# A change to a kernel

A Trainium2 kernel in raw Bass. Each change is traced through the code before it is run; then its result is given, and at the end why.

## The inputs

From the reference program:

~~~python
D_MODEL = 1024
BATCH = 1
SEQ = 256
DEPTH = 1
A_HEADS = 8
A_HEAD_DIM = 64
A_WIDTH = A_HEADS * A_HEAD_DIM
MOBA_BLOCK = 256
MOBA_TOPK = 3
MOBA_Q_CHUNK = 32
B_HEADS = 8
B_NOPE = 64
B_ROPE = 32
B_V = 64
B_WIDTH = B_HEADS * B_V
Q_LORA = 256
KV_LORA = 128
MLA_Q_BLOCK = 128
PEER_HEADS = 8
PEER_NKEYS = 128
PEER_EXPERTS = PEER_NKEYS * PEER_NKEYS
PEER_HALF = 128
PEER_QDIM = 2 * PEER_HALF
PEER_TOPK = 16
PEER_TOKEN_CHUNK = 128
ROPE_THETA = 10000.0
RMS_EPS = 1e-6
IN_WIDTHS = (A_WIDTH, A_WIDTH, A_WIDTH, Q_LORA, KV_LORA, B_ROPE, D_MODEL, D_MODEL)
IN_TOTAL = 3 * A_WIDTH + Q_LORA + KV_LORA + B_ROPE + 2 * D_MODEL
DEPTH_2 = 2
PLE_DIM = 256
N_EVEN = (DEPTH_2 + 1) // 2
N_ODD = DEPTH_2 // 2
A_WIDTH_2 = D_MODEL // 2
A_GROUPS = 4
A_GROUP_DIM = A_WIDTH_2 // A_GROUPS
A_CHUNK = 128
B_HEADS_2 = 4
B_HEAD_DIM = (D_MODEL // 2) // B_HEADS_2
B_WIDTH_2 = B_HEADS_2 * B_HEAD_DIM
B_CONV = 4
B_CHUNK = 64
C_HEADS = 8
C_HEAD_DIM = D_MODEL // (2 * C_HEADS)
Q_BLOCK = 128
def setup_inputs(seed=0):
    out = dict(first_inputs(seed))
    for name, value in second_inputs(seed + 1).items():
        if name != "x":
            out[name + "_2"] = value
    return out
def setup_inputs(seed=0):
    import zlib
    import numpy as np
    out = dict(_drawn_inputs(seed))
    spreads = {}
    factors = {'mix_norm_g': 7.725,
     'q_norm_g': 8.0,
     'kv_norm_g': 8.0,
     'ffn_norm_g': 26.08,
     'gmlp_v_gain_2': 3.643,
     'gdn_a_log_2': 3.092,
     'attn_q_gain_2': 2.991,
     'attn_k_gain_2': 3.301,
     'diff_lambda_2': 5.582,
     'ln_ple_2': 5.002}
    for name, (base, spread) in spreads.items():
        noise = np.random.default_rng([zlib.crc32(name.encode()), seed]).standard_normal(out[name].shape)
        drawn = base * np.exp(spread * noise) if base else spread * noise
        out[name] = __import__('jax').numpy.asarray(drawn.astype(out[name].dtype))
    for name, factor in factors.items():
        out[name] = (out[name] * factor).astype(out[name].dtype)
    return out
~~~

## The kernel

This version passes the check below. Parts that the changes do not touch are left out, as marked.

~~~python
from contextlib import ExitStack
import math
import numpy as np
import concourse.bass as bass
from concourse import mybir
F32 = mybir.dt.float32
F32R = mybir.dt.float32r
BF16 = mybir.dt.bfloat16
FP16 = mybir.dt.float16
U32 = mybir.dt.uint32
I32 = mybir.dt.int32
ACT = mybir.ActivationFunctionType
ALU = mybir.AluOpType
AX_X = mybir.AxisListType.X
P = 128
# ... lines 16 to 26 left out
PE_H, NKEYS, TOPK = 8, 128, 16
# ... lines 28 to 31 left out
GATE = 2.0 ** 15
TURN = [6.28125, 0.00193500518798828125, 2 * math.pi - 6.28125 - 0.00193500518798828125]
D_FF = 4 * D
PLE = 256
LAM_INIT = 0.8 - 0.6 * math.exp(-0.3)
RING = 4
AHEAD = 3
# ... lines 39 to 62 left out
def chunk_plan():
    plan, first = [], {}
    def rows(name, src, blocks, c0, width):
        first[name] = len(plan)
        plan.extend((src, "row", k, c0, width) for k in blocks)
    def cols(name, src, blocks):
        first[name] = len(plan)
# ... lines 70 to 88 left out
    for layer in range(2):
        if layer:
# ... lines 91 to 95 left out
            first["out_o"] = len(plan)
            plan.extend(("w_out_o", "pair", b, 512 * n, D) for n, b in OUT_ORDER)
        first[f"mlp{layer}"] = len(plan)
        for f in range(D_FF // P + 1):
            if f < D_FF // P:
                plan.append((f"w_mlp1_{layer}", "col", f, 0, D))
# ... lines 102 to 105 left out
    return plan, first
PLAN, FIRST = chunk_plan()
GROUPS = ["qk", "vc", "ga", "qup", "kvup", "br_a", "br_b", "wout", "v", "zba", "uv", "out_e",
          "mlp0", "gate0", "ple0", "q1", "k1", "mlp1", "gate1", "ple1"]
U0, V0 = FIRST["u"], FIRST["v"]
HALF = NKEYS // 2
QUAD = 4
BETWEEN = 2180
# ... lines 114 to 119 stand in the diff
LOOPS.update({FIRST[f"mlp{n}"] + MLP_SKIP: MLP_ROUNDS for n in range(2)})
SOLVE = [
    ("a", "kbT", "kT", -1), ("aT", "kT", "kbT", -1),
    ("N2", "N1T", "N1", 1), ("N2T", "N1", "N1T", 1),
    ("Y+", "YT", "N2", 2), ("YT+", "N2", "YT", 2),
# ... lines 125 to 141 left out
    for name, count in signals:
# ... lines 143 to 173 left out
def program(nc, ins, out):
    ctx = ExitStack()
    with ctx:
        base = -(-nc.sbuf_base // 32) * 32
        def at(name, offset, shape, dtype=F32):
            return nc.alloc_sbuf_tensor_at(name, shape, dtype, offset=base + offset)
        sems = {}
        def sem(name):
            name = SHARED.get(name, (name, 0))[0]
            if name not in sems:
                sems[name] = ctx.enter_context(nc.semaphore(name))
            return sems[name]
        def upto(name, value):
            return value + SHARED.get(name, (name, 0))[1]
        KB = 1024
        BIG, HT, MISC = 48 * KB, 176 * KB, 192 * KB
        w_raw = at("w_raw", 0, [P, RING, 1024])
        w_hi = at("w_hi", 16 * KB, [P, RING, 1024], F32R)
        w_lo = at("w_lo", 32 * KB, [P, RING, 1024], F32R)
# ... lines 193 to 247 left out
        def big(name, kb, shape, dtype=F32):
            assert kb * KB + 4 * int(np.prod(shape[1:])) <= 128 * KB, name
            return at(name, BIG + int(kb * KB), shape, dtype)
# ... lines 251 to 275 left out
        sums = big("sums", 119.625, [P, 16, 2])
# ... lines 277 to 279 left out
        act_e = big("act_e", 0, [P, NKEYS, SEQ])
        QPT = big("QPT", 64, [P, 16, SEQ])
        KST = big("KST", 80, [P, 16, NKEYS])
        SC = big("SC", 88, [P, NT, 16, NKEYS])
# ... lines 284 to 290 left out
        tk_pf = big("tk_pf", 115, [P, 2, NT, PE_H, TOPK])
        tk_c = big("tk_c", 117, [P, 256])
        tk_sel = big("tk_sel", 118, [P, 2, NT, PE_H, TOPK])
        tk_e = big("tk_e", 96, [P, PE_H, TOPK, TOPK])
        W_hi = at("W_hi", HT, [P, 4, SEQ], F32R)
# ... lines 296 to 301 stand in the diff
        RB = big("RB", 119, [P, SEQ])
        QKVF = big("QKVF", 9, [P, 12, SEQ])
        UV = big("UV", 21, [P, NT, D])
        Z = big("Z", 29, [P, NT, 512])
        Qt = big("Qt", 33, [P, NT, G_H, P])
# ... lines 307 to 362 left out
        acc = [ctx.enter_context(nc.psum_tensor(f"acc{i}", [P, 512], F32)) for i in range(4)]
        col = [ctx.enter_context(nc.psum_tensor(f"col{i}", [P, 512], F32)) for i in range(2)]
        mb = [ctx.enter_context(nc.psum_tensor(f"mb{i}", [P, 512], F32)) for i in range(2)]
# ... lines 366 to 428 left out
        def used(eng, j, i=0):
            eng.wait_ge(sem(f"used{j % RING}"), upto(f"used{j % RING}", j // RING + i + 1))
        @block.sync
        def _(sp):
            sp.dma_start(X[:, 0, :], x_dram[:, 0, :]).then_inc(sem("x0_in"), 16)
            sp.dma_start(cols[:, :], ins["cols"]).then_inc(sem("cols_in"), 16)
            def load(j, src=None, i=0):
                s = j % RING
                use = j // RING + i
                if j >= RING:
                    sp.wait_ge(sem(f"hi{s}"), upto(f"hi{s}", use))
                    sp.wait_ge(sem(f"lo{s}"), upto(f"lo{s}", use))
                width = PLAN[j][4]
                dst = w_raw[:, s, 0:width]
                if PLAN[j][1] == "pair":
                    dst = dst.rearrange("p (k c) -> p k c", k=2)
                sp.dma_start(dst, src_of(j) if src is None else src).then_inc(sem(f"raw{s}"), 16)
            j = 0
            while j < len(PLAN):
                if j == RING:
                    sp.dma_start(pos_i[:, :], ins["positions"]).then_inc(sem("pos_in"), 16)
                    sp.dma_start(rows_f[:, :], ins["freqs"].to_broadcast([P, N_FREQ])).then_inc(
                        sem("freq_in"), 16)
                if j == FIRST["query"] + 5:
                    sp.wait_ge(sem("ev_wout"), upto("ev_wout", 4))
                    sp.dma_start(KST[:, :, :], ins["sub_keys"]).then_inc(sem("keys_in"), 16)
                if j == FIRST["query"] + 8:
                    sp.wait_ge(sem("ev_wout"), upto("ev_wout", 4))
# ... lines 457 to 476 stand in the diff
                j += 1
            for b in range(4):
                t, c = b // 2, slice((b % 2) * 512, (b % 2 + 1) * 512)
                sp.wait_ge(sem("x_ple1"), upto("x_ple1", b + 1))
                sp.dma_start(out_dram[:, t, c], X[:, t, c]).then_inc(sem("stored"), 16)
            sp.wait_ge(sem("stored"), 64)
            sp.wait_ge(sem("x_spilled"), 16)
        @block.tensor
        def _(pe):
            mm = nc.tensor.matmul
            def hi_in(j, i=0):
                pe.wait_ge(sem(f"hi{j % RING}"), upto(f"hi{j % RING}", j // RING + i + 1))
            def lo_in(j, i=0):
                pe.wait_ge(sem(f"lo{j % RING}"), upto(f"lo{j % RING}", j // RING + i + 1))
            def chunk_in(j, i=0):
                hi_in(j, i)
                lo_in(j, i)
            def row_chunk(j, i, hi, lo, first, last, freed=None, second_half=None, order=range(NT),
# ... lines 495 to 514 left out
                m.then_inc(sem(f"used{s}"), 1)
            def row_group(g, freed, hi=None, lo=None, blocks=None, norm=None, before=None,
                          stream=None, last_by_half=False, **chunk):
                j0 = FIRST[g]
                hi = hi or (lambda k: lambda t: hT_hi[:, k, t * P:(t + 1) * P])
                lo = lo or (lambda k: lambda t: hT_lo[:, k, t * P:(t + 1) * P])
                count = last_of[g] - j0 + 1
# ... lines 522 to 531 left out
            def col_chunk(j, i, bank, norm=None, hi=hT_hi, lo=hT_lo):
# ... lines 533 to 543 left out
                m.then_inc(sem(f"used{s}"), 1)
# ... lines 545 to 598 left out
            def scores(u):
# ... lines 600 to 605 left out
                mm(col[u % 2][:, P:3 * P], q[:, P:2 * P], k, start=True, stop=True).then_inc(
                    sem("scores"), 1)
            def causal_fills(u, probs, done, freed):
# ... lines 609 to 613 left out
                m.then_inc(sem(done), 1)
            def values(u, pt, v, o, done):
                mm(o(0), pt[:, 0:P], v(0), start=True, stop=True)
                mm(o(1), pt[:, P:2 * P], v(0), start=True, stop=False)
                mm(o(1), pt[:, 2 * P:3 * P], v(1), start=False, stop=True).then_inc(sem(done), 1)
# ... lines 619 to 641 left out
            def y_map(br, b, bank, done):
# ... lines 643 to 648 left out
                m.then_inc(sem(done), 1)
            def gate_b(u):
# ... lines 651 to 667 left out
                if kk:
                    m.then_inc(sem(f"used{s}"), 1)
# ... lines 670 to 727 left out
            for n in range(16):
# ... lines 729 to 737 left out
                col_chunk(FIRST["query"] + n, 0, n % 2, norm=T_QUERY if n == 0 else None,
                          hi=hq_hi, lo=hq_lo)
                if n in (5, 8, 12):
                    key_scores((5, 8, 12).index(n))
            def u_chunk(q, r):
                n = r * 4 + q
                if not (isinstance(n, int) and n < 2):
                    pe.wait_ge(sem("u_sum"), n - 1)
                slot = (U0 + q) % RING
                chunk_in(U0 + q, r)
                wh = w_hi[:, slot, :].rearrange("p (k n) -> p k n", k=KD)
                wl = w_lo[:, slot, :].rearrange("p (k n) -> p k n", k=KD)
                both = col[q % 2][:, :].rearrange("p (a s) -> p a s", a=2)
# ... lines 751 to 755 left out
                m.then_inc(sem(f"used{slot}"), 1)
            def gates(s):
                pe.wait_ge(sem("hot"), s + 1)
                if s >= 2:
                    pe.wait_ge(sem("gated"), s - 1)
                for t in range(QUAD):
                    o = mb[s % 2][:, t * P:(t + 1) * P]
# ... lines 763 to 770 stand in the diff
                    pe.wait_ge(sem("W_lo"), n + 1)
                    row_chunk(V0 + q, r, lambda t: hi[:, q, t * P:(t + 1) * P],
                              lambda t: lo[:, q, t * P:(t + 1) * P],
                              first and q == 0, last and q == 3,
                              second_half=(lambda: pe.wait_ge(sem("u_gated"), STEPS))
                              if first and q == 0 else None)
# ... lines 777 to 783 left out
            with pe.Fori(1, LOOPED // 4) as r:
# ... lines 785 to 794 left out
                u_chunk(n % 4, n // 4)
            pe.wait_ge(sem("pk_E"), upto("pk_E", 2))
            for s in range(0, STEPS, 2):
                gates(s)
                gates(s + 1)
# ... lines 800 to 808 stand in the diff
            pe.wait_ge(sem("r_diag"), 1)
            for t in range(NT):
                m = mm(mb[0][:, t * P:(t + 1) * P], ones[:, :], RD[:, t, :], start=True, stop=True)
            m.then_inc(sem("r_row"), 1)
            for n in range(12):
# ... lines 814 to 816 left out
            def token_major():
# ... lines 818 to 822 left out
                for t in range(NT):
                    mm(col[t][:, 0:G_H], masks[:, 2, :], stat[:, 16 + 4 * t:20 + 4 * t], start=True,
# ... lines 825 to 848 left out
            def uv_half(k, t):
# ... lines 850 to 853 left out
                for n, (a, b) in enumerate(splits_of(j)):
                    o, end = acc[2 * t + n][:, 0:b - a], k == KD - 1
# ... lines 856 to 860 left out
                if t:
                    m.then_inc(sem(f"used{s}"), 1)
# ... lines 863 to 883 left out
            def out_half(k, t):
# ... lines 885 to 888 left out
                for n, (a, b) in enumerate(splits_of(j)):
                    o, end = acc[2 * t + n][:, 0:b - a], k == KD - 1
# ... lines 891 to 895 left out
                if t:
                    m.then_inc(sem(f"used{s}"), 1)
# ... lines 898 to 1021 left out
            def gated_projection(layer):
# ... lines 1023 to 1029 left out
                for b in range(4):
                    t, c = b // 2, slice((b % 2) * 512, (b % 2 + 1) * 512)
                    pe.wait_ge(sem(f"ev_gate{layer}"), upto(f"ev_gate{layer}", b + 1))
                    for k in range(PLE // P):
                        s, r, end = (j0 + k) % RING, slice(t * P, (t + 1) * P), k == PLE // P - 1
# ... lines 1035 to 1169 left out
        def _(act):
            f = nc.scalar.activation
            counts = {}
            def then(ins, name):
                counts[name] = counts.get(name, 0) + 1
                ins.then_inc(sem(name), 1)
                act.wait_ge(sem(name), upto(name, counts[name]))
            def split(j, i=0):
                s = j % RING
                act.wait_ge(sem(f"raw{s}"), upto(f"raw{s}", (j // RING + 1 + i) * 16))
                if j >= RING:
                    used(act, j - RING, i)
                w = PLAN[j][4] if j < len(PLAN) else D
                f(w_hi[:, s, 0:w], w_raw[:, s, 0:w], ACT.Copy).then_inc(sem(f"hi{s}"), 1)
            done = [0]
# ... lines 1185 to 1195 left out
            def turned(turn, dst=hT_hi, behind=()):
                for k in range(KD):
                    if k % 2 == 0:
                        act.wait_ge(sem("xnT"), 4 * (turn - (turn > T_EXPERTS)) + k // 2 + 1)
                    f(dst[:, k, :], banks_of(turn)[k // 2][:, (k % 2) * SEQ:(k % 2 + 1) * SEQ],
                      ACT.Copy, scale=gain_of(turn, k)).then_inc(sem("hT_hi"), 1)
# ... lines 1202 to 1211 left out
            halves = lambda m: lambda t, n: m[:, t, n * 512:(n + 1) * 512]
            def stream_hi(name, fills=range(4)):
                for b in fills:
                    act.wait_ge(sem(name + "_T"), upto(name + "_T", b + 1))
                    f(hT_hi[:, 2 * b:2 * b + 2, :].rearrange("p k s -> p (k s)"), mb[b % 2][:, :],
                      ACT.Copy).then_inc(sem(name + "_H"), 1)
# ... lines 1218 to 1245 left out
            for b in range(4):
                act.wait_ge(sem("qa_T"), upto("qa_T", b + 1))
                f(QTA[:, 2 * b:2 * b + 2, :].rearrange("p a s -> p (a s)"), mb[b % 2][:, :],
                  ACT.Copy, scale=-A_DH ** -0.5 if b < 2 else 1.0).then_inc(sem("qa_E"), 1)
# ... lines 1250 to 1254 left out
            def copy_probs(u, dst, full, free, n, signal):
# ... lines 1256 to 1258 left out
                f(dst[:, n % 2, :], mb[n % 2][:, 0:3 * P], ACT.Copy).then_inc(sem(signal), 1)
# ... lines 1260 to 1267 left out
            for u in range(A_H + B_H):
# ... lines 1269 to 1271 left out
                f(Pr[:, u % 2, 0:P], Sm[:, u % 2, 0:P], ACT.Exp, bias=mx[:, u, 0:1], scale=-1.0,
                  accum_out=sums[:, u, 0:1]).then_inc(sem("exp0"), 1)
                f(Pr[:, u % 2, P:3 * P], Sm[:, u % 2, P:3 * P], ACT.Exp, bias=mx[:, u, 1:2],
                  scale=-1.0, accum_out=sums[:, u, 1:2]).then_inc(sem("exp"), 1)
                if u == 1:
                    for n in range(2):
# ... lines 1278 to 1280 left out
                        f(VB[:, 1, 4 * n:4 * n + 4, :], kv[:, :, B_NOPE:], ACT.Copy).then_inc(
# ... lines 1282 to 1290 left out
                if 12 <= u <= 13:
                    b = u - 12
                    act.wait_ge(sem("yA_T"), b + 1)
                    f(yA_hi[:, 2 * b:2 * b + 2, :].rearrange("p k s -> p (k s)"), mb[(u + 1) % 2][:, :],
                      ACT.Copy).then_inc(sem("yA_H"), 1)
# ... lines 1296 to 1308 left out
            def key_scores(b):
                for t in range(NT):
                    act.wait_ge(sem("scT"), 2 * b + t + 1)
                    f(SC[:, t, 4 * b:4 * b + 4, :].rearrange("p a n -> p (a n)"), mb[t][:, :],
                      ACT.Copy, scale=rstd[:, t:t + 1]).then_inc(sem("sc"), 1)
            for n in range(16):
                if n == 3:
                    for k in range(KD):
                        if k % 2 == 0:
                            act.wait_ge(sem("fullT"), k + 2)
                        f(hT_hi[:, k, :], block_of(T_EXPERTS, k), ACT.Copy).then_inc(
# ... lines 1320 to 1324 left out
                f(QPT[:, n, :], col[n % 2][:, 0:SEQ], ACT.Copy).then_inc(sem("qp"), 1)
            def u_chunk(q, r):
                split(U0 + q + AHEAD, r)
                act.wait_ge(sem("u_sum"), r * 4 + q + 1)
                f(act_e[:, r * 4 + q, :], sum_ps[q % 2], ACT.Gelu).then_inc(sem("gelu"), 1)
            def keep_gates(s):
# ... lines 1331 to 1334 left out
                f(act_e[:, known:NKEYS, tok], gate[:, known:NKEYS, :], ACT.Copy).then_inc(
                    sem("gate_kept"), 1)
            def gelu_gated(s):
                n, known = HALF + s, QUAD * (s + 1)
                act.wait_ge(sem("u_sum"), n + 1)
# ... lines 1340 to 1359 left out
            for s in range(STEPS - 1):
# ... lines 1361 to 1363 left out
                split(U0 + HALF + s + AHEAD)
            keep_gates(STEPS - 1)
            gelu_gated(STEPS - 2)
            def first_hi(q):
                f(W0_hi[:, q, :], act_e[:, q, :], ACT.Copy).then_inc(sem("W_hi"), 1)
            act.wait_ge(sem("gated"), STEPS)
            first_hi(0)
            first_hi(1)
            split(U0 + HALF + STEPS - 1 + AHEAD)
            gelu_gated(STEPS - 1)
            def gated_hi(r, q):
                c = 4 * r + q % 4 if q < 4 else 4 * (r + 1) + q % 4
                q, n = q % 4, r if q < 4 else r + 1
                if not (isinstance(c, int) and c < 4):
                    used(act, V0 + q, n - 1)
                f(W_hi[:, q, :], act_e[:, c, :], ACT.Copy).then_inc(sem("W_hi"), 1)
            def v_round(r, count=4):
                for q in range(4):
# ... lines 1382 to 1392 stand in the diff
            row_squares("ev_v", (1,))
            split_to(FIRST["zba"] + 7)
            row_squares("x_final", range(NT))
            split_to(FIRST["qkv_e"] + 1)
            act.wait_ge(sem("r12"), 1)
            for t in range(NT):
                x = f(RD[:, t, :], ident[:, :], ACT.Copy, scale=r12[:, t:t + 1])
# ... lines 1400 to 1403 left out
            for t in range(NT):
                acc_full(act, "zba", 2 * t + 1)
                f(stat[:, 8 * t:8 * t + 8], acc[2 * t + 1][:, 0:8], ACT.Copy,
                  scale=r12[:, t:t + 1]).then_inc(sem("ba"), 1)
            act.wait_ge(sem("sp"), upto("sp", 1))
# ... lines 1409 to 1421 left out
            act.wait_ge(sem("sp"), upto("sp", 2))
# ... lines 1423 to 1451 left out
            def odd_maps(ns):
                for n in ns:
                    act.wait_ge(sem("fT_T"), upto("fT_T", n + 1))
                    f(fT[:, n % 4, n // 4, :, :].rearrange("p h d -> p (h d)"), mb[1][:, :],
                      ACT.Copy).then_inc(sem("fT_A"), 1)
# ... lines 1457 to 1485 left out
            for s, (result, _, _, _) in enumerate(SOLVE):
# ... lines 1487 to 1492 left out
                for t in range(NT):
                    if result in PLAIN:
                        n = NT * s + t
                        act.wait_ge(sem("sv"), n + 1)
                        f(plain[result][:, t, :, :].rearrange("p h f -> p (h f)"),
                          solve_banks[n % 6][:, :], ACT.Copy).then_inc(sem("sv_A"), 1)
# ... lines 1499 to 1505 left out
            def delta_hi(t):
                act.wait_ge(sem("oc_T"), upto("oc_T", 3 + t))
                f(hT_hi[:, 4:8, t * P:(t + 1) * P], mb[t][:, :].rearrange("p (k s) -> p k s", k=4),
                  ACT.Copy).then_inc(sem("oc_H"), 1)
# ... lines 1510 to 1577 left out
            for b in range(4):
                act.wait_ge(sem("qm_T"), upto("qm_T", b + 1))
                f(QKT[:, 2 * b:2 * b + 2, :].rearrange("p a s -> p (a s)"), mb[b % 2][:, :],
                  ACT.Copy).then_inc(sem("qm_E"), 1)
# ... lines 1582 to 1591 left out
            def o1_hi(b, bank):
                act.wait_ge(sem("o1_T"), b + 1)
                f(hT_hi[:, 2 * b:2 * b + 2, :].rearrange("p k s -> p (k s)"), bank[:, :],
                  ACT.Copy).then_inc(sem("o1_H"), 1)
# ... lines 1596 to 1624 left out
        def _(pool):
            g = nc.gpsimd
            counts = {}
            def then(ins, name):
                counts[name] = counts.get(name, 0) + 1
                ins.then_inc(sem(name), 1)
                pool.wait_ge(sem(name), upto(name, counts[name]))
# ... lines 1632 to 1644 left out
            def rest(j, i=0):
                s = j % RING
                pool.wait_ge(sem(f"hi{s}"), upto(f"hi{s}", j // RING + 1 + i))
                if j >= RING:
                    used(pool, j - RING, i)
# ... lines 1650 to 1655 stand in the diff
                causal_mask(causal1, NEG)
                for c, base in ((0, 0), (1, P), (2, 0)):
                    g.iota(dist[:, c * P:(c + 1) * P], [[-1, P]], base=base, channel_multiplier=1,
                           allow_small_or_imprecise_dtypes=True).then_inc(sem("iota"), 1)
                then(g.memset(ones[:, :], 1.0), "ones")
# ... lines 1661 to 1674 left out
                    within(m, size)
                triangle(0, -1, -1, 1)
                triangle(1, -1, 1, -1)
                triangle(2, 0, 1, -1)
                then(g.tensor_tensor(masks[:, 4, :], masks[:, 5, :], masks[:, 3, :], ALU.subtract),
                     "masks")
                then(g.tensor_tensor(masks[:, 5, :], ones[:, :], masks[:, 5, :], ALU.subtract),
                     "masks")
                pool.wait_ge(sem("wst_in"), 16)
                g.affine_select(out=WST[:, :, :], in_=WST[:, :, :], compare_op=ALU.is_ge, fill=0.0,
                                base=0, pattern=[[0, M_G], [1, P]], channel_multiplier=-1).then_inc(
                    sem("wst"), 1)
            then(g.memset(minus_half[:, :], -0.5), "half")
            norms = [0]
            def row_rstd():
                for t in range(NT):
                    r = slice(t, t + 1)
                    pool.wait_ge(sem("ss"), 4 * norms[0] + 2 * t + 2)
                    then(g.tensor_tensor(ms[:, r], ss[:, t, 0:1], ss[:, t, 1:2], ALU.add), "ms")
                    then(g.tensor_scalar(ms[:, r], ms[:, r], EPS, None, ALU.add), "ms")
# ... lines 1695 to 1697 left out
            def rope_cs(heads_=None):
                cs = [ang[:, :, ph, 32:48] for ph in (1, 0)]
                return cs if heads_ is None else [c.unsqueeze(2).to_broadcast([P, NT, heads_, 16])
                                                  for c in cs]
            def rotate_key():
# ... lines 1703 to 1712 left out
                g.tensor_tensor(rk[4], rk[0], rk[1], ALU.subtract).then_inc(sem("rope_k"), 1)
                g.tensor_tensor(rk[5], rk[2], rk[3], ALU.add).then_inc(sem("rope_k"), 1)
                pool.wait_ge(sem("rope_k"), 6)
                for n in range(2):
                    g.tensor_copy(KF[:, :, :, 64 + 16 * n:80 + 16 * n],
                                  rk[4 + n].unsqueeze(2).to_broadcast([P, NT, 8, 16])).then_inc(
                        sem("rope_b"), 1)
            def rotate_queries():
# ... lines 1721 to 1730 left out
                g.tensor_tensor(x1, rq[0], rq[1], ALU.subtract).then_inc(sem("rope_p"), 1)
                pool.wait_ge(sem("rope_p"), 5)
                g.tensor_tensor(x2, rq[2], rq[3], ALU.add).then_inc(sem("rope_q"), 1)
# ... lines 1734 to 1753 left out
            def delta_and_gmlp_maps():
# ... lines 1755 to 1765 left out
                for t in range(NT):
                    for m in range(M_G):
                        i = 4 * t + m
                        x = UV[:, t, 512 + m * P:512 + (m + 1) * P]
                        last = g.tensor_scalar(x, x, gsum[:, i:i + 1], gvar[:, i:i + 1], ALU.add,
# ... lines 1771 to 1781 left out
            while j < len(PLAN):
# ... lines 1783 to 1792 left out
                for layer in range(2):
                    if j == FIRST[f"gate{layer}"]:
                        row_rstd()
                        have_rstd(pool, R_MLP[layer])
                        g.tensor_tensor(rsq, rstd[:, :], rstd[:, :], ALU.mult).then_inc(
# ... lines 1798 to 1803 stand in the diff
                    with pool.Fori(0, LOOPS[j]) as i:
                        for q in range(4):
                            rest(j + q, i)
                    j += 4 * LOOPS[j]
                    continue
# ... lines 1809 to 1838 left out
        def _(dve):
            v = nc.vector
            counts = {}
            def then(ins, name="dve"):
                counts[name] = counts.get(name, 0) + 1
                ins.then_inc(sem(name), 1)
                dve.wait_ge(sem(name), upto(name, counts[name]))
# ... lines 1846 to 1857 left out
            def turned(turn, hi=hT_hi, lo=hT_lo, behind=()):
                for k in range(KD):
                    if k % 2 == 0:
                        dve.wait_ge(sem("hT_hi"), KD * turn + k + 2)
                    v.scalar_tensor_tensor(
# ... lines 1863 to 1865 left out
                        op0=ALU.mult, op1=ALU.subtract).then_inc(sem("hT"), 1)
                    if k in behind:
                        early_lo(behind.index(k))
            def stream_T(name, fills=range(4)):
                for b in fills:
                    dve.wait_ge(sem(name + "_H"), upto(name + "_H", b + 1))
                    k = slice(2 * b, 2 * b + 2)
                    v.tensor_tensor(hT_lo[:, k, :].rearrange("p k s -> p (k s)"), mb[b % 2][:, :],
                                    hT_hi[:, k, :].bitcast(F32).rearrange("p k s -> p (k s)"),
                                    ALU.subtract).then_inc(sem(name + "_E"), 1)
# ... lines 1876 to 1909 left out
            def early_lo(j):
                s, w = j % RING, PLAN[j][4]
                dve.wait_ge(sem(f"hi{s}"), upto(f"hi{s}", j // RING + 1))
                if j >= RING:
                    used(dve, j - RING)
                v.tensor_tensor(w_lo[:, s, 0:w], w_raw[:, s, 0:w], w_hi[:, s, 0:w].bitcast(F32),
                                ALU.subtract).then_inc(sem(f"lo{s}"), 1)
# ... lines 1917 to 2026 left out
            halves = [(t, n) for n in range(2) for t in range(NT)]
            gated = {}
# ... lines 2029 to 2067 left out
            for k in range(KD):
                if k % 2 == 0:
                    dve.wait_ge(sem("hT_hi"), KD * T_EXPERTS + k + 2)
                v.tensor_tensor(hT_lo[:, k, :], block_of(T_EXPERTS, k),
                                hT_hi[:, k, :].bitcast(F32), ALU.subtract).then_inc(sem("hT"), 1)
            summed = [0]
            def both_halves():
# ... lines 2075 to 2078 left out
                v.tensor_reduce(sum_ps[n % 2], col[n % 2][:, :].rearrange("p (a s) -> p s a", a=2),
                                AX_X, ALU.add).then_inc(sem("u_sum"), 1)
# ... lines 2081 to 2114 left out
            first = first_ps.rearrange("p (t h a) -> p t h a", t=NT, h=PE_H)
# ... lines 2116 to 2142 left out
            done = {}
            for m in range(2):
                for t in range(NT):
# ... lines 2146 to 2149 left out
                    def in_turn(ops):
                        for p, hs in enumerate(parts):
                            room(352)
                            if p in done:
                                dve.wait_ge(sem("dve"), done[p])
# ... lines 2155 to 2207 left out
            def apply_gates(s):
# ... lines 2209 to 2212 left out
                dve.wait_ge(sem("gate_kept"), s + 1)
                dve.wait_ge(sem("gelu"), known)
                e = act_e[:, 0:known, tok]
                v.tensor_tensor(e, gate[:, 0:known, :], e, ALU.mult).then_inc(sem("gated"), 1)
            def merge(s):
                dve.wait_ge(sem("gelu"), HALF + s + 1)
                dve.wait_ge(sem("gate_kept"), s + 1)
                dve.wait_ge(sem("gated"), s + 1)
# ... lines 2221 to 2223 left out
            def gated_lo(c, q, hi=W_hi, lo=W_lo):
                dve.wait_ge(sem("W_hi"), c + 1)
                v.tensor_tensor(lo[:, q, :], act_e[:, c, :], hi[:, q, :].bitcast(F32),
                                ALU.subtract).then_inc(sem("W_lo"), 1)
# ... lines 2228 to 2235 left out
            for s in range(STEPS):
                if s:
                    both_halves()
                if s + 2 < STEPS:
# ... lines 2240 to 2243 left out
                if s + 2 < STEPS:
                    second_hot(s + 2)
            gated_lo(0, 0, W0_hi, W0_lo)
            gated_lo(1, 1, W0_hi, W0_lo)
            both_halves()
            merge(STEPS - 1)
            def weight_lo(j, i):
                s = j % RING
                dve.wait_ge(sem(f"hi{s}"), upto(f"hi{s}", j // RING + 1 + i))
# ... lines 2253 to 2267 stand in the diff
            dve.wait_ge(sem("rows_in"), 16)
            for t in range(NT):
                have_rstd(dve, R_LAST, t)
                for h in range(2):
                    c = slice(h * 512, (h + 1) * 512)
# ... lines 2273 to 2282 left out
            then(v.tensor_tensor(th(sp_x), th(sp_a), over(rows[:, R_DT:R_DT + 4], [P, NT, 4], 1),
                                 ALU.add))
            then(v.tensor_scalar(sp_e, sp_x, -1.0, None, ALU.mult))
            then(v.tensor_tensor(sp_e, sp_e, sp_x, ALU.min), "sp")
            def softplus():
                dve.wait_ge(sem("sp_exp"), upto("sp_exp", 1))
                then(v.tensor_scalar(sp_u, sp_e, 1.0, None, ALU.add), "sp")
# ... lines 2290 to 2426 left out
            def delta_lo(t):
                dve.wait_ge(sem("oc_H"), upto("oc_H", 3 + t))
                s = slice(t * P, (t + 1) * P)
                v.tensor_tensor(hT_lo[:, 4:8, s], mb[t][:, :].rearrange("p (k s) -> p k s", k=4),
                                hT_hi[:, 4:8, s].bitcast(F32), ALU.subtract).then_inc(
# ... lines 2432 to 2688 left out
~~~

## The check

Each version is built for the chip and then run in the instruction-level simulator with its race detector on. The run must end, and the outputs must be finite and agree with the reference within bounds. A version can fail by a data race, a semaphore race, a deadlock, NaN or inf, wrong values, a read of memory that it has not written, or a refusal by the build. The simulator fills memory that was never written with NaN and refuses most reads of bytes that still belong to an earlier tile.

## Change 1, to the kernel above

~~~diff
--- before.py
+++ after.py
@@ -114,6 +114,8 @@
 FILLED_AT = HALF - 4
 STEPS = SEQ // QUAD
 LOOPED = HALF - 4
+PAIRED, UNPAIRED = 6, NKEYS // 4 - 1
+PAIRS_V = UNPAIRED - PAIRED
 MLP_SKIP = 3
 MLP_ROUNDS = (D_FF // P - 2) // 2
 LOOPS = {U0: NKEYS // 4, V0: NKEYS // 4}
@@ -296,6 +298,14 @@
         W_lo = at("W_lo", HT + 12 * KB, [P, 4, SEQ], F32R)
         XB = at("XB", HT + 4 * KB, [P, NT, D])
         rows = big("rows", 0, [P, R_ALL])
+        VT_hi = big("VT_hi", 0, [P, 4, 512], F32R)
+        VT_lo = big("VT_lo", 8, [P, 4, 512], F32R)
+        VS = big("VS", 16, [P, 4, P])
+        VS_hi = big("VS_hi", 18, [P, 4, P], F32R)
+        VS_lo = big("VS_lo", 20, [P, 4, P], F32R)
+        VE = big("VE", 16, [P, 512])
+        SUMS_OVER = 22
+        VT = at("VT", HT + 4 * KB, [P, 4, 512])
         hq_hi = big("hq_hi", 0, [P, KD, SEQ], F32R)
         hq_lo = big("hq_lo", 8, [P, KD, SEQ], F32R)
         RD = big("RD", 93, [P, NT, P])
@@ -457,20 +467,27 @@
                     sp.dma_start(x_spill, X[:, :, :]).then_inc(sem("x_spilled"), 16)
                 if j == FIRST["zba"]:
                     used(sp, V0 + 1)
+                    sp.wait_ge(sem("T_lo"), 2 * PAIRS_V)
                     sp.wait_ge(sem("x_spilled"), 16)
                     sp.dma_start(XB[:, :, :], x_spill).then_inc(sem("x_back"), 16)
                     sp.wait_ge(sem("gate"), STEPS)
                     sp.dma_start(WST[:, :, :], ins["gmlp_w"]).then_inc(sem("wst_in"), 16)
                     sp.wait_ge(sem("W_lo"), ROWS_OVER)
+                    sp.wait_ge(sem("paired"), PAIRS_V)
                     sp.dma_start(rows[:, :], ins["rows"].to_broadcast([P, R_ALL])).then_inc(
                         sem("rows_in"), 16)
                 if j in LOOPS:
-                    with sp.Fori(0, LOOPS[j]) as i:
+                    looped = PAIRED + 1 if j == V0 else LOOPS[j]
+                    with sp.Fori(0, looped) as i:
                         for q in range(4):
                             name, kind, b = PLAN[j + q][:3]
                             n = i * (PLAN[j + 4 + q][2] - b) + b
                             src = ins[name][n] if kind == "col" else ins[name][bass.ds(n * P, P), :]
                             load(j + q, src, i)
+                    for i in range(looped, LOOPS[j]):
+                        sp.wait_ge(sem("t_sum"), 3 * (i - PAIRED))
+                        for q in range(4):
+                            load(j + 4 * i + q)
                     j += 4 * LOOPS[j]
                     continue
                 load(j)
@@ -763,8 +780,38 @@
                     mm(o, hot2[:, s % 2, t, :], hot1_hi[:, s % 2, t, :], start=True, stop=False)
                     m = mm(o, hot2[:, s % 2, t, :], hot1_lo[:, s % 2, t, :], start=False, stop=True)
                 m.then_inc(sem("gate"), 1)
-            def v_round(r, first=False, last=False):
-                for q in range(4):
+            def v_pair(r, first=False, last=False):
+                s0, s1 = V0 % RING, (V0 + 1) % RING
+                a, b = slice(0, 512), slice(512, 1024)
+                def product(o, hi, lo, b_hi, b_lo, begin=False, end=False):
+                    mm(o[:, :], hi, b_hi, start=begin, stop=False)
+                    mm(o[:, :], hi, b_lo, start=False, stop=False)
+                    return mm(o[:, :], lo, b_hi, start=False, stop=end)
+                if first:
+                    pe.wait_ge(sem("u_sum"), NKEYS)
+                    pe.wait_ge(sem("gated"), STEPS)
+                    pe.wait_ge(sem("gate_kept"), STEPS)
+                pe.wait_ge(sem("W_hi"), r * 4 + 2)
+                pe.wait_ge(sem("W_lo"), r * 4 + 2)
+                chunk_in(V0, r)
+                product(col[0], W_hi[:, 0, 0:P], W_lo[:, 0, 0:P], w_hi[:, s0, a], w_lo[:, s0, a],
+                        first, last).then_inc(sem(f"used{s0}"), 1)
+                chunk_in(V0 + 1, r)
+                product(acc[0], W_hi[:, 1, 0:P], W_lo[:, 1, 0:P], w_hi[:, s1, a], w_lo[:, s1, a])
+                pe.wait_ge(sem("S_hi"), r - (PAIRED - 1))
+                pe.wait_ge(sem("S_lo"), r - (PAIRED - 1))
+                product(acc[1], VS_hi[:, 3, :], VS_lo[:, 3, :], w_hi[:, s1, b],
+                        w_lo[:, s1, b]).then_inc(sem(f"used{s1}"), 1)
+                for i, (o, n, t) in enumerate(((col[1], 1, 1), (mb[1], 0, 0), (mb[0], 2, 2))):
+                    if i % 2 == 0:
+                        pe.wait_ge(sem("T_hi"), r * 2 - (2 * PAIRED - 1 - i // 2))
+                        pe.wait_ge(sem("T_lo"), r * 2 - (2 * PAIRED - 1 - i // 2))
+                    product(o, VS_hi[:, n, :], VS_lo[:, n, :], VT_hi[:, t, :], VT_lo[:, t, :],
+                            first, last)
+                product(acc[2], W_hi[:, 1, P:2 * P], W_lo[:, 1, P:2 * P], VT_hi[:, 3, :],
+                        VT_lo[:, 3, :]).then_inc(sem("paired"), 1)
+            def v_round(r, first=False, last=False, chunks=range(4)):
+                for q in chunks:
                     n = r * 4 + q
                     hi, lo = (W0_hi, W0_lo) if first and q < 2 else (W_hi, W_lo)
                     pe.wait_ge(sem("W_hi"), n + 1)
@@ -800,9 +847,16 @@
                 u_chunk(s % 4, (HALF + s) // 4)
                 u_chunk((s + 1) % 4, (HALF + s + 1) // 4)
             v_round(0, first=True)
-            with pe.Fori(1, NKEYS // 4 - 1) as r:
+            with pe.Fori(1, PAIRED) as r:
                 v_round(r)
-            v_round(NKEYS // 4 - 1, last=True)
+            v_pair(PAIRED, first=True)
+            v_round(PAIRED, chunks=(2, 3))
+            with pe.Fori(PAIRED + 1, UNPAIRED - 1) as r:
+                v_pair(r)
+                v_round(r, chunks=(2, 3))
+            v_pair(UNPAIRED - 1, last=True)
+            v_round(UNPAIRED - 1, chunks=(2, 3))
+            v_round(UNPAIRED, last=True)
             raw_T(T_EVEN, "ev_v")
             row_group("zba", "ev_v", norm=T_EVEN)
             pe.wait_ge(sem("ones"), 1)
@@ -1382,11 +1436,41 @@
                     split(V0 + q + AHEAD, r)
                     if q < count:
                         gated_hi(r, q + 2)
+            def next_pair(r, first=False):
+                j, s = V0 + 4, V0 % RING
+                act.wait_ge(sem(f"raw{s}"), upto(f"raw{s}", (j // RING + 1 + r) * 16))
+                used(act, j - RING, r)
+                f(w_hi[:, s, 0:512], w_raw[:, s, 0:512], ACT.Copy).then_inc(sem(f"hi{s}"), 1)
+                split(j + 1, r)
+                if first:
+                    used(act, V0 + 1, r)
+                    act.wait_ge(sem("W_lo"), SUMS_OVER)
+                else:
+                    act.wait_ge(sem("paired"), r - (PAIRED - 1))
+                f(W_hi[:, 0:2, :], act_e[:, bass.ds(r * 4 + 4, 2), :], ACT.Copy).then_inc(
+                    sem("W_hi"), 2)
+                act.wait_ge(sem("s_sum"), r * 3 - 3 * (PAIRED - 2))
+                f(VS_hi[:, :, :], VS[:, :, :], ACT.Copy).then_inc(sem("S_hi"), 1)
+                for i in range(2):
+                    act.wait_ge(sem("t_sum"), r * 3 - (3 * PAIRED - 4 - 2 * i))
+                    f(VT_hi[:, 2 * i:2 * i + 2, :], VT[:, 2 * i:2 * i + 2, :], ACT.Copy).then_inc(
+                        sem("T_hi"), 1)
+            def paired_round(r, first=False):
+                split(V0 + AHEAD, r)
+                gated_hi(r, 2)
+                gated_hi(r, 3)
+                next_pair(r, first)
+                split(V0 + 6, r)
             act.wait_ge(sem("u_gated"), STEPS)
             v_round(0)
-            with act.Fori(1, NKEYS // 4 - 1) as r:
+            with act.Fori(1, PAIRED - 1) as r:
                 v_round(r)
-            v_round(NKEYS // 4 - 1, count=2)
+            paired_round(PAIRED - 1, first=True)
+            with act.Fori(PAIRED, UNPAIRED - 1) as r:
+                paired_round(r)
+            act.wait_ge(sem("paired"), PAIRS_V)
+            v_round(UNPAIRED - 1)
+            v_round(UNPAIRED, count=2)
             done[0] = FIRST["zba"] + AHEAD
             row_squares("ev_v", (0,))
             turned(T_EVEN)
@@ -1650,6 +1734,38 @@
                 w = PLAN[j][4]
                 g.tensor_tensor(w_lo[:, s, 0:w], w_raw[:, s, 0:w], w_hi[:, s, 0:w].bitcast(F32),
                                 ALU.subtract).then_inc(sem(f"lo{s}"), 1)
+            def sums(r, first=False):
+                c = r * 4 + 4
+                a = [act_e[:, c, :].rearrange("p (a s) -> p a s", a=2),
+                     act_e[:, bass.ds(c, 2), P:2 * P], act_e[:, c, 0:P], act_e[:, c + 1, 0:P]]
+                g.tensor_tensor(VS[:, 0:2, :], a[0], a[1], ALU.subtract).then_inc(sem("s_sum"), 1)
+                s0, s1 = V0 % RING, (V0 + 1) % RING
+                for q, s in enumerate((s0, s1)):
+                    pool.wait_ge(sem(f"raw{s}"),
+                                 upto(f"raw{s}", ((V0 + 4 + q) // RING + 1 + r) * 16))
+                if not first:
+                    pool.wait_ge(sem("T_lo"), r * 2 - 2 * (PAIRED - 1))
+                done = r * 3 - 3 * (PAIRED - 1)
+                halves = w_raw[:, :, :].rearrange("p r (n c) -> p (r n) c", n=2)
+                b11, b22 = 2 * s0, 2 * s1 + 1
+                g.tensor_tensor(VT[:, 0:2, :], halves[:, b22:b11 + 1:b11 - b22, :],
+                                halves[:, b11 + 1, :].unsqueeze(1).to_broadcast([P, 2, 512]),
+                                ALU.add).then_inc(sem("t_sum"), 1)
+                pool.wait_ge(sem("t_sum"), done + 1)
+                pool.wait_ge(sem("s_sum"), done + 1)
+                g.tensor_tensor(VT[:, 2, :], VT[:, 1, :], halves[:, b22, :], ALU.add).then_inc(
+                    sem("t_sum"), 1)
+                g.tensor_tensor(VS[:, 2, :], VS[:, 1, :], a[2], ALU.subtract).then_inc(
+                    sem("s_sum"), 1)
+                pool.wait_ge(sem("t_sum"), done + 2)
+                pool.wait_ge(sem("s_sum"), done + 2)
+                g.tensor_tensor(VT[:, 3, :], VT[:, 2, :], halves[:, b22 - 1, :], ALU.add).then_inc(
+                    sem("t_sum"), 1)
+                g.tensor_tensor(VS[:, 3, :], VS[:, 2, :], a[3], ALU.add).then_inc(sem("s_sum"), 1)
+            def paired_round(r, first=False):
+                sums(r, first)
+                pool.wait_ge(sem("S_lo"), r - (PAIRED - 2))
+                rest(V0 + AHEAD, r)
             def block_masks():
                 pool.wait_ge(sem("gate"), STEPS)
                 used(pool, V0 + 1)
@@ -1798,6 +1914,10 @@
                             sem("rsq"), 1)
                 if j == V0 + AHEAD:
                     block_masks()
+                    pool.wait_ge(sem("W_lo"), SUMS_OVER)
+                    paired_round(PAIRED - 1, first=True)
+                    with pool.Fori(PAIRED, UNPAIRED - 1) as r:
+                        paired_round(r)
                     j = FIRST["zba"] + AHEAD
                     continue
                 if j in LOOPS and j != V0:
@@ -2253,15 +2373,59 @@
                 used(dve, j - RING, i)
                 v.tensor_tensor(w_lo[:, s, :], w_raw[:, s, :], w_hi[:, s, :].bitcast(F32),
                                 ALU.subtract).then_inc(sem(f"lo{s}"), 1)
-            with dve.Fori(0, NKEYS // 4 - 1) as r:
+            def v_round(r):
                 for q in range(4):
                     gated_lo(r * 4 + q + 2, (q + 2) % 4)
                     weight_lo(V0 + q + AHEAD, r)
+            def paired_round(r):
+                gated_lo(r * 4 + 2, 2)
+                gated_lo(r * 4 + 3, 3)
+                j, s = V0 + 4, V0 % RING
+                dve.wait_ge(sem(f"hi{s}"), upto(f"hi{s}", j // RING + 1 + r))
+                used(dve, j - RING, r)
+                v.tensor_tensor(w_lo[:, s, 0:512], w_raw[:, s, 0:512], w_hi[:, s, 0:512].bitcast(F32),
+                                ALU.subtract).then_inc(sem(f"lo{s}"), 1)
+                weight_lo(j + 1, r)
+                dve.wait_ge(sem("W_hi"), r * 4 + 6)
+                v.tensor_tensor(W_lo[:, 0:2, :], act_e[:, bass.ds(r * 4 + 4, 2), :],
+                                W_hi[:, 0:2, :].bitcast(F32), ALU.subtract).then_inc(sem("W_lo"), 2)
+                dve.wait_ge(sem("S_hi"), r - (PAIRED - 2))
+                v.tensor_tensor(VS_lo[:, :, :], VS[:, :, :], VS_hi[:, :, :].bitcast(F32),
+                                ALU.subtract).then_inc(sem("S_lo"), 1)
+                for i in range(2):
+                    dve.wait_ge(sem("T_hi"), r * 2 - (2 * PAIRED - 3 - i))
+                    n = slice(2 * i, 2 * i + 2)
+                    v.tensor_tensor(VT_lo[:, n, :], VT[:, n, :], VT_hi[:, n, :].bitcast(F32),
+                                    ALU.subtract).then_inc(sem("T_lo"), 1)
+                weight_lo(V0 + 6, r)
+            def pair_sums():
+                dve.wait_ge(sem("paired"), PAIRS_V)
+                dve.wait_ge(sem("x_back"), 16)
+                def add(src, t, n, sign):
+                    c = slice(n * 512, (n + 1) * 512)
+                    then(v.scalar_tensor_tensor(out=XB[:, t, c], in0=src[:, :], scalar=sign / GATE,
+                                                in1=XB[:, t, c], op0=ALU.mult, op1=ALU.add))
+                then(v.tensor_copy(VE[:, :], col[0][:, :]))
+                add(col[0], 0, 0, 1.0)
+                then(v.tensor_tensor(VE[:, :], mb[0][:, :], VE[:, :], ALU.add))
+                add(VE, 0, 1, -1.0)
+                add(col[1], 0, 1, 1.0)
+                add(col[1], 1, 1, 1.0)
+                then(v.tensor_tensor(VE[:, :], mb[1][:, :], VE[:, :], ALU.add))
+                add(VE, 1, 0, 1.0)
+                add(VE, 1, 1, -1.0)
+            with dve.Fori(0, PAIRED - 1) as r:
+                v_round(r)
+            paired_round(PAIRED - 1)
+            with dve.Fori(PAIRED, UNPAIRED - 1) as r:
+                paired_round(r)
+            v_round(UNPAIRED - 1)
             for q in range(4):
                 if q < 2:
                     gated_lo(NKEYS - 2 + q, q + 2)
+                if q == 1:
+                    pair_sums()
                 weight_lo(V0 + q + AHEAD, NKEYS // 4 - 1)
-            dve.wait_ge(sem("x_back"), 16)
             residual("v", XB, 1.0 / GATE)
             dve.wait_ge(sem("ev_v"), upto("ev_v", 4))
             turned(T_EVEN)
~~~

### Trace

1. Hunks in order.
 - Constants: PAIRED = 6, UNPAIRED = 128//4 - 1 = 31, PAIRS_V = 25.
 - Buffers: VT_hi at big 0-8 KB, VT_lo 8-16, VS 16-18, VS_hi 18-20, VS_lo 20-22, VE 16-18; VT at HT+4..12 KB, on XB's bytes.
 - SP: V loads loop for rounds 0..6, then unrolled rounds 7..31 behind `t_sum`; the XB and `rows` loads gain waits on `T_lo` and `paired`.
 - PE: `v_pair` uses col, mb and acc[0..2], waiting on S_hi/S_lo/T_hi/T_lo and incrementing `paired`.
 - PE schedule: rounds 0..5 plain, 6..30 paired, 31 plain.
 - ACT: `next_pair` and `paired_round` for r = 5..29.
 - Pool: `sums` and `paired_round`, called after `block_masks()`.
 - DVE: `paired_round`, and `pair_sums` into XB.

2. Overlay on act_e. One chunk of act_e is 256 × 4 = 1 KB, so big 0-22 KB is chunks 0..21. Are they all consumed first? Pool waits `sem("W_lo"), SUMS_OVER`, which is 22 and means `gated_lo` of chunk 21 is complete. DVE reaches that in round r = 4 (chunk 4·4+5 = 21), and each `gated_lo` follows the ACT copy through `W_hi`. ACT carries the same wait when `first`. Closed by those two waits.

3. Arithmetic of the pair. With A11, A21 the token halves of chunk c and A12, A22 those of chunk c+1, VS is A11-A21, A21-A22, VS1-A11, VS2+A12. VT is B22+B12, B11+B12, VT1+B22, VT2+B21. This is the seven-product scheme with signs folded in.
 - C11 = col0 + A12·B21.
 - C12 = -(col0+mb0) + col1 + VS3·B22.
 - C21 = (col0+mb0+mb1) + A22·VT3.
 - C22 = -(col0+mb0+mb1) + col1.
 
 The `add` calls in `pair_sums` have exactly these signs, and acc[2t+n] takes the direct products. The values agree.

4. The slice `halves[:, b22:b11 + 1:b11 - b22, :]` needs s1 < s0. With s0 = 3 and s1 = 0 it is 1:7:5, rows 1 and 6, which are B22 and B11. U0's residue is left out, so this is not decided here.

5. Semaphore counts at the first pair (r = 5 on ACT, Pool and DVE, r = 6 on PE).
 - ACT waits `s_sum` ≥ 15-12 = 3, then `t_sum` ≥ 1 and ≥ 3.
 - DVE waits `S_hi` ≥ 1, then `T_hi` ≥ 1 and ≥ 2.
 - PE waits `S_hi`/`S_lo` ≥ 1, then `T_hi`/`T_lo` ≥ 12-11 = 1 and 12-10 = 2.
 - At r = 6 ACT waits `paired` ≥ 1 before rewriting W_hi, VS_hi and VT_hi; Pool waits `T_lo` ≥ 2 before VT.
 - Pool rewrites VS only after `S_lo` ≥ 1 from its previous trip.
 - At the end there are 25 trips: `T_lo` = 50 = 2·PAIRS_V and `paired` = 25.
 
 The counts match.

6. Same-engine hazards on Pool. The Trainium skill says consecutive Pool instructions are no barrier between Q7 cores. VT[2] reads VT[1] after `t_sum` ≥ done+1, and VT[3] after done+2; VS is alike. Both inputs are in SBUF. Closed by those waits.

7. Who splits `V0 + AHEAD`? DVE does it in rounds 0..4 and 30, 31; Pool's `rest` does rounds 5..29. Each waits `used` of the preceding chunk in that slot, which PE gives only after that chunk's `lo`, so the two incrementing engines are ordered.

8. w_raw reuse. Pool reads slots s0 and s1 of round 6 in `sums(5)`. SP puts `sp.wait_ge(sem("t_sum"), 3 * (i - PAIRED))` before round i, so round 7 needs `t_sum` ≥ 3. That orders the overwrite, and makes SP depend on Pool's first `sums`.

9. What must Pool pass before that first `sums`? The printed order at `if j == V0 + AHEAD:` is `block_masks()`, then the `W_lo` wait, then `paired_round(PAIRED - 1, first=True)`. The body of `block_masks` starts with waits on `gate` and `used(pool, V0 + 1)`, satisfied in round 0. At the same indentation follow `causal_mask`, the iotas, `ones`, the triangles, and then `pool.wait_ge(sem("wst_in"), 16)` with the `affine_select` on WST. The function appears to end only at the outdented `then(g.memset(minus_half...` line. Lines 1661 to 1674 are left out, but the printed statements on both sides share one body level.

10. Who raises `wst_in`? Only the SP transfer `sp.dma_start(WST[:, :, :], ins["gmlp_w"])` is printed, under `if j == FIRST["zba"]`. SP's `j` reaches that value only after the V entry has run `for i in range(looped, LOOPS[j])` to i = 31 and `j += 4 * LOOPS[j]`. GROUPS also places "zba" after "v".

11. Run by hand: SP finishes the looped V loads, at most through round 6, and arrives at i = 7 needing `t_sum` ≥ 3. Pool is still in `block_masks` at `wst_in` ≥ 16, so `t_sum` = 0. SP cannot issue the WST load before passing i = 7 (and later i = 31, needing 75). Even inside the zba block the WST load now stands behind `T_lo` ≥ 50, which also needs Pool's sums. The cycle is Pool → `wst_in` → SP → `t_sum` → Pool. Before the change the wait was harmless because no V load depended on Pool here.

12. Does anything else let the others go on? ACT stops in `next_pair(5)` at `s_sum` ≥ 3. DVE stops in `paired_round(5)` at `S_hi` ≥ 1. PE stops in round 5 at q = 3, since `lo` for V0+3 comes from Pool's `rest`. No other engine is printed as incrementing `wst_in` or `t_sum`.

13. Remaining places. XB lies on VT's bytes and waits `T_lo` ≥ 50; `pair_sums` waits `paired` and `x_back`. VE reuses VS's bytes after VS's last readers. The first `v_pair` waits `u_sum`, `gated` and `gate_kept` before taking col and mb. The extent of `rows` against VE at 16 KB rests on R_ALL, which is left out.

14. Weighing: arithmetic, overlays and counts hold up. The cycle in step 11 needs no special schedule and is met around round 5 of the V phase, before any output. The one reservation is that the left-out lines might split the WST part into another function. The forecast is a deadlock: Pool waiting on `wst_in`, SP on `t_sum`.

Verdict before the run: it deadlocks (chance of passing: 12 in 100).

### Result

The version deadlocked.

~~~text
DeadlockException: Deadlock detected!
simulate(): machine quiescent with 37 timeline(s) still parked — deadlock:
  core 0 I-10523: parked on SemWait { wait: SyncWait { sync_type: semaphore, id: 124, ant_name: Some("wst_in"), wait_mode: sem_ge_imm, wait_value: Some(16), wait_reg: None }, receive_overhead_ns: 35 }
  core 0 I-13524: parked on SemWait { wait: SyncWait { sync_type: semaphore, id: 163, ant_name: Some("S_hi"), wait_mode: sem_ge_imm, wait_value: Some(1), wait_reg: None }, receive_overhead_ns: 7 }
  core 0 I-14612: parked on SemWait { wait: SyncWait { sync_type: semaphore, id: 113, ant_name: Some("lo2"), wait_mode: sem_ge_reg, wait_value: None, wait_reg: Some("SP_tmp_477") }, receive_overhead_ns: 0 }
  core 0 I-5088: parked on SemWait { wait: SyncWait { sync_type: semaphore, id: 113, ant_name: Some("lo2"), wait_mode: sem_ge_reg, wait_value: None, wait_reg: Some("PE_tmp_5048") }, receive_overhead_ns: 29 }
[cut]
~~~

## Trying a fix

Step 11 found the cycle. The printed `wst_in` ≥ 16 is Pool's wait, `S_hi` ≥ 1 DVE's. One correction: SP's `lo2` wait is register-held, hence inside its loop, likely on `rest(V0 + AHEAD, 5)`, before i = 7. Pool must pair before `block_masks()`. The list is cut.

~~~diff
--- before.py
+++ after.py
@@ -1914,9 +1914,9 @@
                             sem("rsq"), 1)
                 if j == V0 + AHEAD:
-                    block_masks()
                     pool.wait_ge(sem("W_lo"), SUMS_OVER)
                     paired_round(PAIRED - 1, first=True)
                     with pool.Fori(PAIRED, UNPAIRED - 1) as r:
                         paired_round(r)
+                    block_masks()
                     j = FIRST["zba"] + AHEAD
                     continue
~~~

Pool now supplies `t_sum`, `s_sum` and `lo` for rounds 5 to 29 without `wst_in`, so SP can reach the WST load. The `W_lo` wait of 22 already implies round 0's `used` through `W_hi`, so the postponed `used` wait loses no order. The printed consumer of `ones` comes after the V phase. The left-out mask addresses, and `rows` against VE, could still hide a second fault, but passing is likelier. Chance of passing: 77 in 100.

The patched version passed the check.

The run confirms that the cycle is gone; no chip ran the patched version. The patch cures the fault, with more order than needed: the masks were not part of the cycle, yet they now wait for Pool's paired rounds as well. To break the cycle, only the `wst_in` wait and its `affine_select` had to move; the masks' addresses are left out. What is given up is the masks' early place in Pool's queue; all paired work stays.

## Why change 1 failed

The deciding rule comes from the code: a wait must not precede, on its engine, work that its own increment depends on. Before the change the wait was safe because DVE made every V chunk's `lo` from round 0's V0+3 on, so no V load waited on Pool work behind `wst_in`.

A chip would hang too (not run); the Trainium skill's page on debugging hangs lists unsatisfiable semaphore waits as a cause.

The trace in hindsight. Steps 9 to 11 decided it: Pool at `wst_in`, whose load SP can reach only past the V loads.

Step 11 is false in "arrives at i = 7 needing `t_sum` ≥ 3". SP stops earlier, in its loop, at i = 6, q = 3, where `load(V0+3)` needs round 5's `lo`. Step 14's "SP on `t_sum`" is false likewise, and in step 11's cycle the link that held SP was this `lo`, not yet `t_sum`.

Step 12's PE and DVE stops agree with the message. The reservation in steps 9 and 14 is settled: the patched version passes with nothing but the call of `block_masks()` moved, so the wait stood in that function. Step 4's residue is unprinted; slot 2 for V0+3 would fit it.

To carry over. When a change makes one engine depend on another engine's new work, list every wait that second engine passes before that work, and check that none is met only by an instruction that must itself come after that work, by its queue or through a wait.
